# A change to a kernel

A Trainium2 kernel in Tile. Each change is traced through the code before it is run; then its result is given, and at the end why.

## The inputs

From the reference program:

~~~python
D_MODEL = 2048
BATCH = 1
SEQ = 256
DEPTH = 1
GDN_HEADS = 8
GDN_HEAD_DIM = 128
GDN_WIDTH = GDN_HEADS * GDN_HEAD_DIM
CONV_WIDTH = 4
GDN_CHUNK = 64
MOBA_HEADS = 8
MOBA_HEAD_DIM = 128
MOBA_WIDTH = MOBA_HEADS * MOBA_HEAD_DIM
MOBA_BLOCK = 256
MOBA_TOPK = 3
MOBA_QCHUNK = 128
NORM_EPS = 1e-6
NEG_INF = -1e30
SPLITS = (3 * GDN_WIDTH, GDN_WIDTH, GDN_HEADS, GDN_HEADS, 3 * MOBA_WIDTH, MOBA_WIDTH, D_MODEL, D_MODEL)
IN_WIDTH = 3 * GDN_WIDTH + GDN_WIDTH + 2 * GDN_HEADS + 3 * MOBA_WIDTH + MOBA_WIDTH + 2 * D_MODEL
D_MIX = D_MODEL
ROPE_THETA = 10000.0
RMS_EPS = 1e-6
NEG_INF_2 = -1e30
TINY = 1e-30
Q_BLOCK = 128
WIDTH_A = D_MIX // 2
HEAD_DIM_A = 128
N_HEADS_A = WIDTH_A // HEAD_DIM_A
N_KV_A = 2
GROUP_A = N_HEADS_A // N_KV_A
KV_A = N_KV_A * HEAD_DIM_A
CMP_BLOCK = 32
CMP_STRIDE = 16
CMP_HIDDEN = 256
SEL_BLOCK = 64
SEL_TOPK = 16
SEL_Q_CHUNK = 32
WIN_A = 512
FORCE_SCORE = 1e4
WIDTH_B = D_MIX - WIDTH_A
HEAD_DIM_B = 64
N_HEADS_B = WIDTH_B // HEAD_DIM_B
def setup_inputs(seed=0):
    out = dict(first_inputs(seed))
    for name, value in second_inputs(seed + 1).items():
        if name != "x":
            out[name + "_2"] = value
    return out
def setup_inputs(seed=0):
    import zlib
    import numpy as np
    out = dict(_drawn_inputs(seed))
    spreads = {}
    factors = {'cmp_k_w1_2': 3.62,
     'cmp_k_w2_2': 3.755,
     'cmp_k_pos_2': 8.0,
     'cmp_v_pos_2': 7.268,
     'sinks_2': 33.8,
     'norm_g_2': 8.0,
     'final_g_2': 32.793}
    for name, (base, spread) in spreads.items():
        noise = np.random.default_rng([zlib.crc32(name.encode()), seed]).standard_normal(out[name].shape)
        drawn = base * np.exp(spread * noise) if base else spread * noise
        out[name] = __import__('jax').numpy.asarray(drawn.astype(out[name].dtype))
    for name, factor in factors.items():
        out[name] = (out[name] * factor).astype(out[name].dtype)
    return out
~~~

## The kernel

This version passes the check below. Parts that the changes do not touch are left out, as marked.

~~~python
from contextlib import ExitStack
import numpy as np
import concourse.bass as bass
import concourse.tile as tile
from concourse import mybir
from concourse.masks import make_identity
F32 = mybir.dt.float32
F32R = mybir.dt.float32r
AF = mybir.ActivationFunctionType
ALU = mybir.AluOpType
AX = mybir.AxisListType
P = 128
S = 256
DM = 2048
NEG = -1e30
EPS = 1e-6
G_GQ, G_GK, G_GV, G_MQ, G_MK, G_MZ, G_GA, G_GB = 0, 4, 8, 12, 16, 20, 24, 32
W1_COLS = list(range(0, 3072, 256)) + list(range(4112, 6160, 256)) + list(range(7184, 12304, 256))
W1_TM = [3072, 3584, 6160, 6672]
# ... lines 20 to 26 stand in the diff
class Kernel:
    def __init__(self, ctx, tc, a):
        self.ctx, self.tc, self.nc, self.a = ctx, tc, tc.nc, a
        pool = lambda name, bufs, **k: ctx.enter_context(tc.tile_pool(name=name, bufs=bufs, reuse_waits="tile", **k))
        self.cp = pool("const", 1)
        self.rawp = pool("raw", 3)
        self.wtp = pool("wt", 6)
        self.bigp = pool("big", 2)
        self.hp = pool("act", 1)
        self.evp = pool("ev", 3)
        self.sp = pool("s1k", 8)
        self.pm = pool("pm", 4, space=bass.MemoryType.PSUM)
        self.ps = pool("ps", 4, space=bass.MemoryType.PSUM)
        self.uid = 0
        self.side = []
    def nm(self, s):
        self.uid += 1
        return f"{s}_{self.uid}"
    def t(self, pool, shape, tag, dt=F32, bufs=None):
        kw = {} if bufs is None else {"bufs": bufs}
        return pool.tile(shape, dt, name=self.nm(tag), tag=tag, **kw)
    def s1(self, shape=None):
        return self.t(self.sp, shape or [P, 256], "s1k")
    def main_ps(self):
        return self.t(self.pm, [P, 512], "mm")
    def side_ps(self):
        return self.t(self.ps, [P, 512], "sd")
    def pump(self, width=3):
        for g in list(self.side[:width]):
            try:
                next(g)
            except StopIteration:
                self.side.remove(g)
    def flush(self, gens=None):
        for g in list(self.side if gens is None else gens):
            while g in self.side:
                i = self.side.index(g)
                try:
                    next(self.side[i])
                except StopIteration:
                    self.side.remove(g)
    def load(self, W, g, i, pool=None, parts=1, n=256, eng=None, raw=None):
# ... lines 69 to 73 left out
        wt = (pool or self.wtp).tile([P, kk, 2 * n], F32R, name=self.nm("wt"), tag="wt") if not isinstance(pool, bass.AP) else \
# ... lines 75 to 95 left out
    def cm_group(self, W, g, x, order=(0, 1, 2, 3)):
        ps = [self.main_ps(), self.main_ps()]
        for i, kq in enumerate(order):
# ... lines 99 to 103 left out
    def tm_group(self, W, g, x, order=range(8), flush_at=None):
        ps = [self.main_ps(), self.main_ps()]
        for i, kq in enumerate(order):
# ... lines 107 to 113 left out
    def tm_half(self, wts, x, t):
        ps = self.main_ps()
        for i, wt in enumerate(wts):
            self.tm_mm(ps, wt, x(i * 2), t, i == 0, i == len(wts) - 1)
        return ps
    def evac(self, ps, out=None, pool=None, tag="evo", bufs=None):
        nc = self.nc
        tmp = self.t(self.evp, [P, 256], "tmp", bufs=2)
        nc.scalar.activation(tmp, ps[:, 256:512], AF.Copy)
        if out is None:
            out = self.t(pool or self.evp, [P, 256], tag, bufs=bufs)
        nc.vector.tensor_tensor(out, ps[:, 0:256], tmp, op=ALU.add)
        return out
    def split(self, src, hi, lo):
        nc = self.nc
        nc.scalar.activation(hi, src, AF.Copy)
# ... lines 130 to 138 stand in the diff
        nc = self.nc
        for k in range(4):
            nc.tensor.transpose(ps[:, k * P:(k + 1) * P], rows[:, k * P:(k + 1) * P], self.ident)
        self.split(ps.rearrange("p (k n) -> p k n", k=4), dst[:, :, t * P:(t + 1) * P], dst[:, :, S + t * P:S + (t + 1) * P])
    def block1(self):
        nc, tc, a, cp = self.nc, self.tc, self.a, self.cp
        W = a["w1"]
        xs = self.t(self.bigp, [P, 2, DM], "b16")
        wx = self.t(self.bigp, [P, 2, 2048], "b16", F32R)
        hT = self.t(self.hp, [P, 16, 512], "h", F32R)
        self.hT1 = hT
        hx = lambda k: hT[:, k:, :]
        es = ExitStack()
        gp = self.gp = es.enter_context(tc.tile_pool(name="gdn", bufs=1, reuse_waits="tile"))
# ... lines 153 to 158 left out
        self.exps = cp.tile([P, 2], F32, name="exps")
        nc.vector.memset(self.exps[:, 0:1], -0.5)
        nc.vector.memset(self.exps[:, 1:2], 0.5)
        wz = self.t(gp, [P, 512], "T", mybir.dt.bfloat16)
        nc.vector.memset(wz, 0.0)
        self.ident = cp.tile([P, P], F32, name="ident")
        make_identity(nc, self.ident)
        pre = [self.side_ps() for _ in range(4)]
        rh = self.t(gp, [4, 1024], "mv", F32R)
        rl = self.t(gp, [4, 512], "vs", F32R)
        nc.scalar.activation(rh, row, AF.Copy)
        nc.vector.tensor_tensor(rl, row[:, 0:512], rh[:, 0:512].bitcast(F32), op=ALU.subtract)
        for i in range(WARM):
            nc.tensor.matmul(pre[0], wz[:, 0:P], wz, start=True, stop=True)
        for c in range(4):
            sel = rh[:, 512 + c * P:512 + (c + 1) * P]
# ... lines 175 to 181 stand in the diff
                                           accum_out=ss2[:, 1:2])
            ss = self.t(self.evp, [P, 1], "ss1")
            nc.vector.tensor_tensor(ss, ss2[:, 0:1], ss2[:, 1:2], op=ALU.add)
            r = self.rstd(ss)
            for c in range(4):
                cs = slice(c * 512, (c + 1) * 512)
                nc.vector.scalar_tensor_tensor(xs[:, t, cs], xs[:, t, cs], r, pre[c], op0=ALU.mult, op1=ALU.mult)
                self.rows_T(xs[:, t, cs], t, hT[:, c * 4:c * 4 + 4, :], self.main_ps())
        norm(0)
        w0 = []
        for i in range(8):
            if i == X1_AT:
                load_x(1)
            raw = {3: lambda: self.t(cp, [P, CPK], "cpk")[:, 0:1024], 4: lambda: self.t(gp, [P, 1024], "zg")}.get(i, lambda: None)()
            w0.append(self.load(a["t1"], 0, i, wx[:, i - 6, :] if i > 5 else None, n=512, raw=raw,
                                eng=nc.gpsimd if i in ON_POOL else None))
        sm = self.sm = cp.tile([P, SM_N], F32, name="sm")
        nc.sync.dma_start(sm, a["sm"])
        self.zg = self.t(gp, [P, 2, 512], "zg")
        def zfin(ps, t):
            zs = self.t(gp, [P, 512], "T")
            nc.scalar.activation(zs, ps, AF.Silu)
            nc.vector.tensor_tensor(self.zg[:, t, :].rearrange("p (h e) -> p h e", h=4),
                                    zs.rearrange("p (h e) -> p h e", h=4),
                                    sm[:, None, SM_GNW:SM_GNW + 128].to_broadcast([P, 4, 128]), op=ALU.mult)
        zfin(self.tm_half(w0, hx, 0), 0)
        norm(1)
        zfin(self.tm_half(w0, hx, 1), 1)
        self.oaT = self.t(self.bigp, [P, 8, 512], "b16", F32R)
        self.obT = self.t(self.bigp, [P, 8, 512], "b16", F32R)
        sg = self.gdn_scalars(hT)
        last = []
        with es:
            for hp in range(4):
                qkv = []
                kq = [[self.t(gp, [P, 512], f"kq{c}{u}", F32R) for u in "hl"] for c in range(2)]
                for i, g in enumerate((G_GQ, G_GK, G_GV)):
                    ps = self.cm_group(W, g + hp, hx)
                    if hp == 0 and i == 0:
                        self.masks()
                        self.side.append(sg)
                    for c in range(2):
                        qkv.append(self.conv(ps[c], (i * 8) + hp * 2 + c, "qkv"[i] + str(c)))
                        if i < 2:
                            n = slice(256 - i * 256, 512 - i * 256)
                            self.split(qkv[-1], kq[c][0][:, n], kq[c][1][:, n])
                if hp == 2:
                    ps = self.tm_group(a["t1"], 1, hx)
                self.flush([sg] + last)
                if hp == 2:
# ... lines 232 to 234 left out
                last = [self.gdn_pair(hp, qkv, kq)]
                self.side += last
                ps = self.cm_group(W, G_MZ + hp, hx)
                zs = []
                for c in range(2):
                    z = self.evac(ps[c])
                    o = self.t(gp, [P, 256], "mz", bufs=2)
                    nc.scalar.activation(o, z, AF.Silu)
                    zs.append(o)
                if hp % 2 == 0:
                    ps = self.tm_group(a["t1"], 2 + hp // 2, hx)
                    mv = self.t(gp, [P, 2, 512], "mv")
                    for t in range(2):
                        nc.scalar.activation(mv[:, t, :], ps[t], AF.Copy)
                v = [mv[:, t, (hp % 2) * 256:(hp % 2) * 256 + 256] for t in range(2)]
                qk = []
                for i, g in enumerate((G_MQ, G_MK)):
                    ps = self.cm_group(W, g + hp, hx)
                    for c in range(2):
                        qk.append(self.evac(ps[c], pool=gp, tag=f"m{i}{c}"))
                last += [self.moba_pair(hp, qk, v, zs)]
                self.side += last[1:]
            self.sigx = tc.tile_pool(name="sig", bufs=8, side="right", reuse_waits="tile")
            self.sigp = self.sigx.__enter__()
            self.sig = {}
            self.gates(0)
            self.gates(1)
            self.flush()
# ... lines 263 to 269 stand in the diff
        self.tri, self.strict, self.ones = cg[:, 0:128], cg[:, 128:256], cg[:, 256:288]
# ... lines 271 to 277 stand in the diff
        hT = self.hT1
        for b, G in enumerate((G_GA, G_GB)):
            ps = self.cm_group(self.a["w1"], G + j, lambda k: hT[:, k:, :])
            for ct in range(2):
                z = self.evac(ps[ct])
                s = self.t(self.sigp, [P, 256], "sig")
                nc.scalar.activation(s, z, AF.Sigmoid)
                self.sig[j, b, ct] = s
    def conv(self, ps, ch, tag):
        nc = self.nc
        x = self.evac(ps)
        w = self.sm[:, SM_CONV + ch * 4:SM_CONV + ch * 4 + 4]
        y = self.s1()
        nc.vector.tensor_scalar(y, x, w[:, 3:4], None, op0=ALU.mult)
        for d in (1, 2, 3):
            nc.vector.scalar_tensor_tensor(y[:, d:], x[:, :256 - d], w[:, 3 - d:4 - d], y[:, d:], op0=ALU.mult, op1=ALU.add)
# ... lines 294 to 296 left out
    def thin(self, name, n, hT, wt, bs, t4):
        nc = self.nc
        raw = self.t(self.rawp, [P, 16 * n], "raw")
        nc.sync.dma_start(raw, self.a[name])
        r3 = raw.rearrange("p (k c) -> p k c", k=16)
        nc.scalar.activation(wt[:, :, 0:n], r3, AF.Copy)
        nc.vector.tensor_tensor(wt[:, :, n:2 * n], r3, wt[:, :, 0:n].bitcast(F32), op=ALU.subtract)
        yield
        ps = self.side_ps()
        for k in range(16):
            nc.tensor.matmul(ps[0:2 * n, :], wt[:, k, :], hT[:, k, :], start=(k == 0), stop=(k == 15))
        nc.scalar.activation(bs, ps[0:2 * n, :], AF.Copy)
        yield
        pt = self.side_ps()
        for i in range(4):
            nc.tensor.transpose(pt[:, i * 2 * n:(i + 1) * 2 * n], bs[:, i * P:(i + 1) * P], self.ident[0:2 * n, 0:2 * n])
        nc.scalar.activation(t4, pt[:, 0:8 * n].rearrange("p (a b) -> p a b", a=4), AF.Copy)
        nc.vector.tensor_tensor(t4[:, 0:2, :], t4[:, 0:2, :], t4[:, 2:4, :], op=ALU.add)
        return t4
    def gdn_scalars(self, hT):
        nc, gp, sm = self.nc, self.gp, self.sm
        t4 = yield from self.thin("ba", 16, hT, self.t(gp, [P, 16, 32], "mv", F32R), self.t(gp, [32, 512], "ob"),
                                   gp.tile([P, 4, 32], F32, name="ba4"))
        ba = gp.tile([P, 2, 16], F32, name="ba_v")
        nc.vector.tensor_tensor(ba, t4[:, 0:2, 0:16], t4[:, 0:2, 16:32], op=ALU.add)
# ... lines 322 to 351 left out
        ps = self.side_ps()
# ... lines 353 to 359 left out
    def gdn_pair(self, hp, qkv, kq):
        zg = self.zg
        nc, gp = self.nc, self.gp
        ident = self.ident
# ... lines 364 to 367 left out
        for c in range(2):
            for s_ in (qkv[c], qkv[2 + c]):
                sq = self.s1()
# ... lines 371 to 409 left out
        vs = self.t(gp, [P, 4, P], "vs")
# ... lines 411 to 414 left out
        for c in range(2):
            kh, kl = kq[c]
            pk, pk1 = self.side_ps(), self.side_ps()
# ... lines 418 to 439 left out
        B = self.t(gp, [32, 16, 16], "B")
# ... lines 441 to 448 left out
        tmp = self.t(gp, [32, 64], "fs", bufs=1)
# ... lines 450 to 543 left out
        po = self.side_ps()
        ob = self.t(gp, [P, 2, 2, P], "ob")
        so = self.t(gp, [P, 2, 2], "so", bufs=2)
        jk = self.t(gp, [P, P], "ojk", bufs=1)
# ... lines 548 to 576 left out
    def moba_pair(self, hp, qk, v, zs):
        nc, gp = self.nc, self.gp
        sc = float(P) ** -0.5
        yield
        for c in range(2):
# ... lines 582 to 586 left out
            Pm = self.t(gp, [P, 384], "mP")
# ... lines 588 to 593 left out
            PT = self.t(gp, [P, 384], "PT", bufs=1)
            nc.scalar.activation(PT, pT[:, 0:384], AF.Copy)
            yield
            po = self.side_ps()
# ... lines 598 to 603 left out
    def softmax384(self, pS, Pm, mask, sc, pool, init=None, sink=None):
        nc = self.nc
        mx = self.t(pool, [P, 2], "mx", bufs=2)
        den = self.t(pool, [P, 2], "den", bufs=2)
        segs = ((0, 128), (128, 384))
        for t, (lo, hi) in enumerate(segs):
            nc.vector.tensor_tensor_reduce(Pm[:, lo:hi], pS[:, lo:hi], mask[:, lo:hi], 1.0, NEG if init is None else init,
                                           op0=ALU.add, op1=ALU.max, accum_out=mx[:, t:t + 1])
        nc.vector.tensor_scalar(mx, mx, -sc, None, op0=ALU.mult)
        for t, (lo, hi) in enumerate(segs):
            nc.scalar.activation(Pm[:, lo:hi], Pm[:, lo:hi], AF.Exp, bias=mx[:, t:t + 1], scale=sc,
                                 accum_out=den[:, t:t + 1])
        if sink is not None:
            se = self.t(pool, [P, 2], "se", bufs=2)
# ... lines 618 to 620 left out
        for t, (lo, hi) in enumerate(segs):
            nc.vector.tensor_scalar(Pm[:, lo:hi], Pm[:, lo:hi], den[:, t:t + 1], None, op0=ALU.mult)
    def merge(self):
        nc, tc, a = self.nc, self.tc, self.a
        self.mp = self.ctx.enter_context(tc.tile_pool(name="act2", bufs=2, reuse_waits="tile"))
        self.mT = [self.t(self.mp, [P, 8, 512], "m", F32R) for _ in range(2)]
        for j in range(8):
            ua = []
            for b, (w, o) in enumerate(((a["wa"], self.oaT), (a["wb"], self.obT))):
                ps = self.cm_group(w, j, lambda k: o[:, k:, :], order=(0, 1))
                for ct in range(2):
                    u = self.evac(ps[ct])
                    s = self.sig[j, b, ct]
                    nc.vector.tensor_tensor(s, u, s, op=ALU.mult)
                    if b:
# ... lines 636 to 639 left out
                        self.split(s0, m[:, 0:256], m[:, 256:512])
            if j < 6:
                self.gates(j + 2)
    def out1(self):
        nc, tc, a = self.nc, self.tc, self.a
        self.sigx.__exit__(None, None, None)
        mx = lambda k: self.mT[k // 8][:, k % 8:, :]
        y = self.t(self.bigp, [P, 2, DM], "b16")
        x1 = self.t(self.bigp, [P, 2, DM], "b16")
# ... lines 649 to 655 stand in the diff
        for c in range(8):
            nc.gpsimd.tensor_copy(ng[c][:, 0:1], self.mT[1][:, 7, 511:512].bitcast(F32))
            nc.gpsimd.dma_start(ng[c], a["ng"][c * 256:(c + 1) * 256].partition_broadcast(P))
        sq = [self.t(self.bcp, [P, 4], "sq", bufs=2) for _ in range(2)]
        h2T = self.t(self.hp, [P, 16, 512], "h", F32R)
        jk = self.t(self.bcp, [P, 512], "jk", mybir.dt.bfloat16)
        def fin(ps, t, g):
            c = slice(g * 512, (g + 1) * 512)
            nc.scalar.activation(jk, ps, AF.Square, accum_out=sq[t][:, g:g + 1])
            nc.vector.tensor_tensor(y[:, t, c], ps, pw[:, c], op=ALU.mult)
        early = (1, 3, 5, 7)
        def post(t):
# ... lines 668 to 674 stand in the diff
                nc.scalar.activation(jk, x1[:, t, c], AF.Square, accum_out=s4[:, q:q + 1])
                for i in early:
                    if i // 2 == q:
                        c = slice(i * 256, (i + 1) * 256)
                        nc.gpsimd.tensor_tensor(y[:, t, c], x1[:, t, c], ng[i], op=ALU.mult)
            ss = self.t(self.evp, [P, 1], "ss1")
            nc.vector.tensor_reduce(ss, s4, AX.X, ALU.add)
            r = self.rstd(ss)
            for q in range(8):
                c = slice(q * 256, (q + 1) * 256)
                if q in early:
                    nc.scalar.activation(y[:, t, c], y[:, t, c], AF.Copy, scale=r)
                else:
                    nc.vector.scalar_tensor_tensor(y[:, t, c], x1[:, t, c], r, ng[q], op0=ALU.mult, op1=ALU.mult)
                if q % 2:
                    self.rows_T(y[:, t, (q - 1) * 256:(q + 1) * 256], t, h2T[:, q * 2 - 2:q * 2 + 2, :], self.side_ps())
# ... lines 691 to 694 left out
        self.wx = self.tc.tile_pool(name="wx", bufs=2, reuse_waits="tile")
        self.wxp = self.wx.__enter__()
        w, x = self.wtp, self.wxp
        wts = [self.load(a["wo"], 3, i, x if i in (4, 5) else w, 2, n=512) for i in range(8)]
        for t in range(2):
            fin(self.tm_half(wts, mx, t), t, 3)
            post(t)
        self.h2T = h2T
    def block2(self):
        nc, tc, a, sm = self.nc, self.tc, self.a, self.sm
        W, hT = a["w2"], self.h2T
        hx = lambda k: hT[:, k:, :]
# ... lines 707 to 739 stand in the diff
        ps = self.cm_group(W, G_KCA, hx)
        for h in range(2):
            self.rope(self.evac(ps[h]), 128, ck["k"][:, h, :])
        ps = self.cm_group(W, G_VCA, hx)
        for h in range(2):
            self.evac(ps[h], ck["v"][:, h, :])
        ps = self.cm_group(W, G_KVB, hx)
        kr = self.s1()
        self.rope(self.evac(ps[0]), 64, kr)
        for hk in range(2):
            for half in range(2):
                nc.scalar.activation(self.kd[half * 64:half * 64 + 64, hk, :], kr[hk * 64:hk * 64 + 64, :], AF.Copy)
        vT = self.evac(ps[1])
        pv = self.side_ps()
        for t in range(2):
            nc.tensor.transpose(pv[:, t * P:(t + 1) * P], vT[:, t * P:(t + 1) * P], self.ident)
        nc.scalar.activation(self.vb, pv[:, 0:256].rearrange("p (t n) -> p t n", t=2), AF.Copy)
        comp = self.compress(F, ck, w2)
        self.side.append(comp)
        def z_heads(g):
            ps = self.cm_group(W, g, hx)
            out = []
            for c in range(2):
                z = self.evac(ps[c])
                zs = self.t(ap, [P, 256], "zg", bufs=4)
                nc.scalar.activation(zs, z, AF.Silu)
                out.append(zs)
            return out
        def q_heads(g):
            ps = self.cm_group(W, g, hx)
            out = []
# ... lines 771 to 793 stand in the diff
        last = []
        for p in range(4):
            zs = z_heads(G_ZB + p)
            qs = q_heads(G_QB + p)
            self.flush(last)
            last = [self.heads_b(p, qs, zs, y2b)]
            self.side += last
            if p in (0, 1):
                next(kg)
        y2a = None
        for p in range(4):
            zs = z_heads(G_ZA + p)
            qs = q_heads(G_QA + p)
            if p == 0:
                self.flush([comp])
                y2a = self.t(self.mp, [P, 8, 512], "m", F32R)
            self.flush(last)
            last = [self.heads_a(p, qs, zs, y2a)]
            self.side += last
        self.y2 = (y2a, y2b)
# ... lines 814 to 820 stand in the diff
            nc.scalar.activation(sw[b + hd:b + dh, :], x[b:b + hd, :], AF.Copy)
        nc.vector.tensor_tensor(sw, sw, sin, op=ALU.mult)
        nc.vector.tensor_tensor(out, x, cos, op=ALU.mult)
        nc.vector.tensor_tensor(out, out, sw, op=ALU.add)
    def compress(self, F, ck, w2):
        nc, ap, a, sm = self.nc, self.ap, self.a, self.sm
        for kind in ("k", "v"):
            pos = sm[:, SM_PK:SM_PK + 32] if kind == "k" else sm[:, SM_PV:SM_PV + 32]
# ... lines 829 to 834 left out
            pc = self.side_ps()
            for i in range(8):
                raw = self.t(self.rawp, [P, 1024], "raw")
                nc.sync.dma_start(raw, a["cw1" + kind][i])
                for j in range(4):
                    nc.tensor.matmul(pc[j * 32:j * 32 + 32, 0:256], F[:, i * 4 + j, :], raw[:, j * 256:(j + 1) * 256],
# ... lines 841 to 843 left out
            c = self.s1()
            nc.scalar.activation(c, pc[:, 0:256], AF.Copy)
            yield
            pt = self.side_ps()
            for e in range(2):
                nc.tensor.transpose(pt[:, e * P:(e + 1) * P], c[:, e * P:(e + 1) * P], self.ident)
            hs = self.s1([P, 2, 32])
            nc.vector.tensor_reduce(hs, pt[:, 0:256].rearrange("p (e g m) -> p e m g", e=2, g=4), AX.X, ALU.add)
            nc.scalar.activation(hs, hs, AF.Silu)
            yield
            pk = self.side_ps()
# ... lines 855 to 867 stand in the diff
        sc = float(P) ** -0.5
        cau3, cmpm = self.cau3, self.cmpm
        Ps = []
        yield
        for c in range(2):
# ... lines 873 to 884 stand in the diff
                    (sA[:, 0:128], 0, cau3[:, 0:128], NEG), (sC[:, 0:16], 528, cmpm[:, 16:32], -1e29),
                    (sC[:, 16:272], 544, cau3[:, 128:384], NEG), (sB[:, 0:256], 272, cau3[:, 0:256], NEG))
            outs = []
            for i, (s, o, m, init) in enumerate(segs):
                dst = Pm[:, o:o + s.shape[1]]
                outs.append(dst)
                nc.vector.tensor_tensor_reduce(dst, s, m, 1.0, init, op0=ALU.add, op1=ALU.max, accum_out=mx[:, i:i + 1])
            nc.vector.tensor_scalar(mx, mx, -sc, None, op0=ALU.mult)
            for i, dst in enumerate(outs):
                nc.scalar.activation(dst, dst, AF.Exp, bias=mx[:, i:i + 1], scale=sc, accum_out=den[:, i:i + 1])
            nc.vector.tensor_scalar(den, den, 1e-30, None, op0=ALU.max)
            nc.vector.reciprocal(den, den)
            nc.vector.tensor_tensor(den.rearrange("p (t b) -> p t b", t=2), den.rearrange("p (t b) -> p t b", t=2),
                                    self.gate[:, :, h * 3:h * 3 + 3], op=ALU.mult)
            for i, dst in enumerate(outs):
                nc.vector.tensor_scalar(dst, dst, den[:, i:i + 1], None, op0=ALU.mult)
# ... lines 901 to 909 stand in the diff
            for i, o in enumerate((144, 544, 0, 400)):
                tr(tA[:, i * P:(i + 1) * P], Pm[:, o:o + P], self.ident)
# ... lines 912 to 937 stand in the diff
        Ps, PTs = [], []
        yield
        for c in range(2):
            ct = p * 2 + c
            hk = ct // 4
            q = qs[c]
            pS = [self.side_ps() for _ in range(2)]
            for i, r in enumerate(halves):
# ... lines 946 to 960 stand in the diff
                for i in range(3):
                    nc.tensor.transpose(pT[:, i * P:(i + 1) * P], Ps[c][:, half, i * P:(i + 1) * P], self.ident)
                nc.scalar.activation(PT[:, half, :], pT[:, 0:384], AF.Copy)
            yield
        for c in range(2):
            ct = p * 2 + c
            vh = slice(ct // 4 * 64, ct // 4 * 64 + 64)
            po = self.side_ps()
            PT = PTs[c]
            for i, r in enumerate(halves):
# ... lines 971 to 977 stand in the diff
    def out2(self):
# ... lines 979 to 995 stand in the diff
                nc.vector.tensor_reduce(ss, sq[t], AX.X, ALU.add)
                r = self.rstd(ss)
                for q in range(4):
                    c = slice(q * 512, (q + 1) * 512)
                    if q == 1:
                        nc.scalar.activation(x1[:, t, c], x1[:, t, c], AF.Copy, scale=r)
                    else:
                        nc.vector.tensor_scalar(x1[:, t, c], x1[:, t, c], r, None, op0=ALU.mult)
# ... lines 1004 to 1008 left out
        self.attx.__exit__(None, None, None)
        with tc.tile_pool(name="wx2", bufs=2, reuse_waits="tile") as x:
            w = self.wtp
            wts = [self.load(a["wo2"], 3, i, x if i in (4, 5) else w, 2, n=512) for i in range(8)]
            for t in range(2):
                fin(self.tm_half(wts, yx, t), t, 3)
# ... lines 1015 to 1020 left out
def pack(inputs):
    f = {k: np.asarray(v) for k, v in inputs.items()}
    def wtiles(w, cols):
        kq = w.shape[0] // 512
        out = np.empty((len(cols), kq, P, 4, 256), np.float32)
        for i, c in enumerate(cols):
            out[i] = w[:, c:c + 256].reshape(kq, 4, P, 256).transpose(0, 2, 1, 3)
        return out.reshape(len(cols), kq, P, 1024)
    def ttiles(ws):
        return np.stack([w.reshape(8, 2, P, 512).transpose(0, 2, 1, 3).reshape(8, P, 1024) for w in ws])
    d = {}
    d["x"] = np.ascontiguousarray(f["x"].reshape(S, DM))
    d["w1"] = wtiles(f["w_in"][0], W1_COLS)
    d["t1"] = ttiles([f["w_in"][0][:, c:c + 512] for c in W1_TM])
    d["t2"] = ttiles([np.concatenate([f["w_in_2"][0][:, 1792:2048], f["w_in_2"][0][:, 2304:2560]], 1)])
    d["ba"] = np.ascontiguousarray(f["w_in"][0][:, 4096:4112].reshape(16, P, 16).transpose(1, 0, 2).reshape(P, 256))
    j = np.arange(P)
    rows = lambda v: np.broadcast_to(v.reshape(1, -1), (P, v.size))
    sm = np.zeros((P, SM_N), np.float32)
# ... lines 1040 to 1047 left out
    f32 = lambda m: m.astype(np.float32)
    le = j[:, None] <= j[None, :]
    cau = np.where(j[None, :] <= j[:, None], 0.0, NEG)
    z = np.zeros((P, P))
    d["c0"] = f32(np.concatenate([cau, z, cau], 1))
    parts = [f32(le), f32(j[:, None] > j[None, :]), np.ones((P, 32)), f32(j[:, None] // 16 == j[None, :] // 16)]
    parts.append(f32(j[:, None] // 32 == j[None, :] // 32))
    parts.append(f32(j[:, None] % 32 // 16 == j[None, :32] // 16))
    for m in (16, 32):
        parts += [f32(j[:, None] % (2 * m) < m), f32(j[:, None] % (2 * m) >= m)]
    d["cg"] = f32(np.concatenate(parts, 1))
    d["wa"] = wtiles(f["w_branch_a"][0], range(0, DM, 256))
    d["wb"] = wtiles(f["w_branch_b"][0], range(0, DM, 256))
    d["wo"] = ttiles(np.split(f["w_out"][0], 4, 1))
    d["wo2"] = ttiles(np.split(f["w_out_2"][0], 4, 1))
    d["w2"] = wtiles(f["w_in_2"][0], W2_COLS)
    d["ga"] = np.ascontiguousarray(f["w_in_2"][0][:, 3584:3608].reshape(16, P, 24).transpose(1, 0, 2).reshape(P, 384))
    d["pre"] = np.concatenate([f["pre_norm_w"].reshape(4, 512), np.kron(np.eye(4, dtype=np.float32), np.ones((1, P), np.float32))], 1)
    d["ng"] = f["norm_g_2"].reshape(DM)
    d["post"] = f["post_norm_w"].reshape(DM)
    d["fin"] = f["final_g_2"].reshape(DM)
    for n in ("k", "v"):
        d["cw1" + n] = np.ascontiguousarray(f[f"cmp_{n}_w1_2"][0].reshape(8, 4, P, 256).transpose(0, 2, 1, 3).reshape(8, P, 1024))
        d["cw2" + n] = np.ascontiguousarray(f[f"cmp_{n}_w2_2"][0].reshape(2, P, P).transpose(1, 0, 2))
    parts = []
    for dh in (128, 64):
        inv = np.float32(10000.0) ** (-np.arange(0, dh, 2, dtype=np.float32) / np.float32(dh))
# ... lines 1075 to 1081 stand in the diff
        parts.append(np.where((16 * c + 31 <= t + b) & (c < 15), 0.0, NEG))
    d["c2"] = f32(np.concatenate(parts, 1))
    return d
def kernel(**inputs):
    import concourse.bacc as _bacc
    import concourse.tile as _tile
    from concourse.bass_utils import run_bass_kernel_spmd as _run
    nc = _bacc.Bacc("TRN2", target_bir_lowering=False, num_devices=1)
    arrays, args = {}, {}
    for name, arr in pack(inputs).items():
        arr = np.ascontiguousarray(arr)
        arrays[f"in_{name}_dram"] = arr
        args[name] = nc.dram_tensor(f"in_{name}_dram", arr.shape, mybir.dt.from_np(arr.dtype), kind="ExternalInput").ap()
    args["out"] = nc.dram_tensor("out_0_dram", (S, DM), F32, kind="ExternalOutput").ap()
    with _tile.TileContext(nc) as tc:
        with ExitStack() as ctx:
            Kernel(ctx, tc, args).run()
    r = _run(nc, [arrays], core_ids=[0])
    return r.results[0]["out_0_dram"].reshape(1, S, DM)
~~~

## The check

Each version is built for the chip and then run in the instruction-level simulator with its race detector on. The run must end, and the outputs must be finite and agree with the reference within bounds. A version can fail by a data race, a semaphore race, a deadlock, NaN or inf, wrong values, a read of memory that it has not written, or a refusal by the build. The simulator fills memory that was never written with NaN and refuses most reads of bytes that still belong to an earlier tile. Tile gives a tile its slot at its first write; tiles of one tag take their slots in the order in which the code first writes them, while other ready work may be reordered; a deadlock over slots is found when the kernel is built.

## Change 1, to the kernel above

~~~diff
--- before.py
+++ after.py
@@ -20,7 +20,7 @@
 G_QA, G_KCA, G_VCA, G_KSA, G_KWA, G_ZA, G_QB, G_KVB, G_ZB = 0, 4, 5, 6, 7, 8, 12, 16, 17
 W2_COLS = list(range(0, 1792, 256)) + [2048] + list(range(2560, 3584, 256)) + list(range(3608, 5912, 256))
 SM_CONV, SM_ALOG, SM_DT, SM_GNW, SM_SINK, SM_PK, SM_PV, SM_N = 0, 96, 104, 112, 240, 256, 288, 320
-CPK, CG_N = 1440, 580
+CPK, CG_N = 1696, 580
 WARM = 4
 X1_AT = 4
 ON_POOL = (0, 2, 4)
@@ -130,9 +130,9 @@
         nc.vector.tensor_tensor(lo, src, hi.bitcast(F32), op=ALU.subtract)
     def rstd(self, ss):
         nc = self.nc
-        v = self.t(self.evp, [P, 1], "rs_v")
+        v = self.t(self.evp, [P, 1], "rs_v", bufs=2)
         nc.vector.tensor_scalar(v, ss, 1.0 / DM, EPS, op0=ALU.mult, op1=ALU.add)
-        r = self.t(self.evp, [P, 1], "rs_r")
+        r = self.t(self.evp, [P, 1], "rs_r", bufs=2)
         nc.gpsimd.tensor_tensor(r, v, self.exps[:, 0:1], op=ALU.pow)
         return r
     def rows_T(self, rows, t, dst, ps):
@@ -175,7 +175,7 @@
             nc.tensor.matmul(pre[c], sel, rh[:, 0:512], start=True, stop=False)
             nc.tensor.matmul(pre[c], sel, rl, start=False, stop=True)
         def norm(t):
-            ss2 = self.t(self.evp, [P, 2], "ss2")
+            ss2 = self.t(self.evp, [P, 2], "ss2", bufs=2)
             j0, j1 = (self.t(gp, [P, 1024], u, mybir.dt.bfloat16) for u in ("U", "ob"))
             nc.scalar.activation(j0, xs[:, t, 0:1024], AF.Square, accum_out=ss2[:, 0:1])
             nc.vector.scalar_tensor_tensor(j1, xs[:, t, 1024:2048], 1.0, xs[:, t, 1024:2048], op0=ALU.mult, op1=ALU.mult,
@@ -263,7 +263,7 @@
     def masks(self):
         nc, cp, a = self.nc, self.cp, self.a
         cg = self.t(cp, [P, CPK], "cpk")
-        c0 = cp.tile([P, 384], F32, name="c0")
+        c0 = cg[:, CG_N:CG_N + 384]
         for o in (cg, c0):
             nc.gpsimd.tensor_copy(o[:, 0:1], self.zg[:, 0, 0:1])
         nc.sync.dma_start(cg[:, 0:CG_N], a["cg"])
@@ -271,7 +271,7 @@
         self.bd, self.bd32, self.bd16, self.half = cg[:, 288:416], cg[:, 416:544], cg[:, 544:576], cg[:, 576:580]
         nc.sync.dma_start(c0, a["c0"])
         self.cau3 = c0
-        self.strict_r = cp.tile([P, P], F32R, name="strict_r")
+        self.strict_r = self.gp.tile([P, P], F32R, name="strict_r")
         nc.scalar.activation(self.strict_r, self.strict, AF.Copy)
     def gates(self, j):
         nc = self.nc
@@ -649,7 +649,8 @@
         self.x1 = x1
         for t in range(2):
             nc.gpsimd.dma_start(x1[:, t, :], a["x"][t * P:(t + 1) * P, :])
-        self.bcp = self.ctx.enter_context(tc.tile_pool(name="bc", bufs=1, reuse_waits="tile"))
+        self.bcx = tc.tile_pool(name="bc", bufs=1, side="right", reuse_waits="tile")
+        self.bcp = self.bcx.__enter__()
         pw = self.t(self.bcp, [P, DM], "bc")
         nc.gpsimd.dma_start(pw, a["post"].partition_broadcast(P))
         ng = [self.s1() for _ in range(8)]
@@ -668,7 +669,7 @@
             ss = self.t(self.evp, [P, 1], "ss1")
             nc.vector.tensor_reduce(ss, sq[t], AX.X, ALU.add)
             r = self.rstd(ss)
-            s4 = self.t(self.evp, [P, 4], "ss4")
+            s4 = self.t(self.evp, [P, 4], "ss4", bufs=2)
             for q in range(4):
                 c = slice(q * 512, (q + 1) * 512)
                 nc.vector.scalar_tensor_tensor(x1[:, t, c], y[:, t, c], r, x1[:, t, c], op0=ALU.mult, op1=ALU.add)
@@ -707,33 +708,35 @@
         c2 = self.t(self.cp, [P, CPK], "cpk")
         nc.scalar.dma_start(c2, a["c2"])
         self.rp = {128: (c2[:, 0:256], c2[:, 256:512]), 64: (c2[:, 512:768], c2[:, 768:1024])}
-        self.wm3, self.cmpm = c2[:, 1024:1408], c2[:, 1408:1440]
-        kv = self.t(self.bigp, [P, 4096], "b16")
-        self.Kall = kv[:, 0:1056].rearrange("p (h n) -> p h n", h=2)
-        vsw = kv[:, 1056:2080].rearrange("p (t n) -> p t n", t=2)
-        self.vs, self.vw = vsw[:, :, 0:256], vsw[:, :, 256:512]
-        self.vc = kv[0:16, 2080:2336]
-        self.kd = kv[:, 2336:2848].rearrange("p (h n) -> p h n", h=2)
-        self.vb = kv[:, 2848:3104].rearrange("p (t n) -> p t n", t=2)
-        self.pc = kv[0:16, 3104:3616].rearrange("p (h n) -> p h n", h=2)
-        self.gate = kv[:, 3616:3664].rearrange("p (t n) -> p t n", t=2)
-        self.sk = kv[:, 3664:3680]
+        self.cau3, self.wm3, self.cmpm = c2[:, 1024:1408], c2[:, 1280:1664], c2[:, 1664:1696]
+        vt = self.t(self.bigp, [P, 4096], "b16", F32R)
+        self.V = vt[:, 0:2048].rearrange("p (u t n) -> p u t n", u=2, t=2)
+        self.PTl = vt[:, 2048:3584].rearrange("p (c n) -> p c n", c=2)
+        self.C = vt[0:96, 3584:4096].rearrange("p (c n) -> p c n", c=2)
         w, x = self.wtp, self.wxp
         wts = [self.load(a["t2"], 0, i, x if i in (4, 5) else w, 2, n=512) for i in range(8)]
         for t in range(2):
-            nc.scalar.activation(vsw[:, t, :], self.tm_half(wts, hx, t), AF.Copy)
+            self.split(self.tm_half(wts, hx, t), self.V[:, 0, t, :], self.V[:, 1, t, :])
         self.wx.__exit__(None, None, None)
+        self.bcx.__exit__(None, None, None)
         self.attx = tc.tile_pool(name="att", bufs=1, reuse_waits="tile")
         ap = self.ap = self.attx.__enter__()
+        self.K = self.t(ap, [P, 2, 2, 528], "k", F32R)
+        self.vc = self.t(ap, [96, 256], "vc", F32R)
+        nc.scalar.activation(self.vc, c2[0:96, 0:256], AF.Copy, scale=0.0)
+        self.gate = self.t(ap, [P, 2, 24], "gate")
+        cs = self.t(self.mp, [P, 4096], "m")
+        self.kd = cs[:, 3264:3776].rearrange("p (h n) -> p h n", h=2)
+        self.vb = cs[:, 3776:4032].rearrange("p (t n) -> p t n", t=2)
+        self.sk = cs[:, 4032:4048]
         nc.vector.tensor_scalar(self.sk, sm[:, SM_SINK:SM_SINK + 16], 8.0, None, op0=ALU.mult)
-        cs = self.t(self.mp, [P, 4096], "m")
         F = cs[:, 0:1024].rearrange("p (n m) -> p n m", n=32)
         w2 = {"k": cs[:, 1024:1280].rearrange("p (e n) -> p e n", e=2), "v": cs[:, 1280:1536].rearrange("p (e n) -> p e n", e=2)}
         ck = {"k": cs[:, 1536:2048].rearrange("p (h n) -> p h n", h=2), "v": cs[:, 2048:2560].rearrange("p (h n) -> p h n", h=2)}
         t4g = cs[:, 3072:3264].rearrange("p (a b) -> p a b", a=4)
         y2b = self.t(self.mp, [P, 8, 512], "m", F32R)
         for n in ("k", "v"):
-            nc.gpsimd.tensor_copy(w2[n][:, 0, 0:1], self.vw[:, 1, 0:1])
+            nc.gpsimd.tensor_copy(w2[n][:, 0, 0:1], self.V[:, 1, 1, 0:1].bitcast(F32))
             nc.gpsimd.dma_start(w2[n], a["cw2" + n])
         for h in range(2):
             nc.gpsimd.memset(F[:, :, h * 16 + 15:h * 16 + 16], 0.0)
@@ -771,23 +774,29 @@
             for c in range(2):
                 q = self.s1()
                 self.rope(self.evac(ps[c]), 128 if g < G_QB else 64, q)
+                if g < G_QB:
+                    q2 = self.t(ap, [P, 2, 256], "qa", F32R, bufs=2)
+                    self.split(q, q2[:, 0, :], q2[:, 1, :])
+                    q = q2
                 out.append(q)
             return out
         def kgroups():
             ps = self.cm_group(W, G_KSA, hx)
             for h in range(2):
-                self.rope(self.evac(ps[h]), 128, self.Kall[:, h, 272:528])
+                ks = self.s1()
+                self.rope(self.evac(ps[h]), 128, ks)
+                self.split(ks, self.K[:, 0, h, 272:528], self.K[:, 1, h, 272:528])
             yield
             ps = self.cm_group(W, G_KWA, hx)
             for h in range(2):
                 kw = self.s1()
                 self.rope(self.evac(ps[h]), 128, kw)
-                nc.scalar.activation(self.Kall[:, h, 0:128], kw[:, 128:256], AF.Copy)
-                nc.scalar.activation(self.Kall[:, h, 128:256], kw[:, 0:128], AF.Copy)
+                self.split(kw[:, 128:256], self.K[:, 0, h, 0:128], self.K[:, 1, h, 0:128])
+                self.split(kw[:, 0:128], self.K[:, 0, h, 128:256], self.K[:, 1, h, 128:256])
             self.side.append(gates())
             yield
         def gates():
-            t4 = yield from self.thin("ga", 24, hT, self.t(ap, [P, 16, 48], "PAB", F32R), cs[0:48, 2560:3072], t4g)
+            t4 = yield from self.thin("ga", 24, hT, vt[:, 2048:2816].rearrange("p (k c) -> p k c", k=16), cs[0:48, 2560:3072], t4g)
             nc.vector.tensor_tensor(self.gate, t4[:, 0:2, 0:24], t4[:, 0:2, 24:48], op=ALU.add)
             nc.scalar.activation(self.gate, self.gate, AF.Sigmoid)
         kg = kgroups()
@@ -814,7 +823,7 @@
     def rope(self, x, dh, out):
         nc = self.nc
         cos, sin = self.rp[dh]
-        sw = self.t(self.ap, [P, 256], "sw")
+        sw = self.s1()
         hd = dh // 2
         for b in range(0, P, dh):
             nc.scalar.activation(sw[b:b + hd, :], x[b + hd:b + dh, :], AF.Copy)
@@ -855,13 +864,15 @@
             if kind == "k":
                 for e in range(2):
                     nc.tensor.matmul(pk[:, 0:32], w2["k"][:, e, :], hs[:, e, :], start=(e == 0), stop=(e == 1))
-                nc.scalar.activation(self.Kall[:, :, 256:272], pk[:, 0:32].rearrange("p (h c) -> p h c", h=2), AF.Copy)
+                self.split(pk[:, 0:32].rearrange("p (h c) -> p h c", h=2), self.K[:, 0, :, 256:272], self.K[:, 1, :, 256:272])
             else:
                 for h in range(2):
                     for e in range(2):
                         nc.tensor.matmul(pk[0:16, h * P:(h + 1) * P], hs[:, e, h * 16:(h + 1) * 16], w2["v"][:, e, :],
                                          start=(e == 0), stop=(e == 1))
-                nc.scalar.activation(self.vc, pk[0:16, 0:256], AF.Copy)
+                for r in (0, 64):
+                    nc.scalar.activation(self.vc[r:r + 16, :], pk[0:16, 0:256], AF.Copy)
+                nc.vector.tensor_tensor(self.vc[32:48, :], pk[0:16, 0:256], self.vc[0:16, :].bitcast(F32), op=ALU.subtract)
             yield
     def heads_a(self, p, qs, zs, y2a):
         nc, ap = self.nc, self.ap
@@ -873,12 +884,12 @@
             h = p * 2 + c
             hk = h // 4
             q = qs[c]
-            K = self.Kall[:, hk, :]
             sA, sB, sC = self.side_ps(), self.side_ps(), self.side_ps()
-            nc.tensor.matmul(sA[:, 0:272], q[:, 0:128], K[:, 128:400], start=True, stop=True)
-            nc.tensor.matmul(sB[:, 0:256], q[:, 128:256], K[:, 0:256], start=True, stop=True)
-            nc.tensor.matmul(sC[:, 0:272], q[:, 128:256], K[:, 256:528], start=True, stop=True)
-            Pm = self.t(ap, [P, 800], "Pm", bufs=3)
+            for o, qt, k in ((sA[:, 0:272], slice(0, 128), slice(128, 400)), (sB[:, 0:256], slice(128, 256), slice(0, 256)),
+                             (sC[:, 0:272], slice(128, 256), slice(256, 528))):
+                for n, (u, w) in enumerate(((0, 0), (0, 1), (1, 0))):
+                    nc.tensor.matmul(o, q[:, u, qt], self.K[:, w, hk, k], start=(n == 0), stop=(n == 2))
+            Pm = self.t(ap, [P, 800], "Pm", bufs=2)
             mx = self.t(ap, [P, 6], "mxa", bufs=2)
             den = self.t(ap, [P, 6], "dena", bufs=2)
             segs = ((sA[:, 128:144], 128, cmpm[:, 0:16], -1e29), (sA[:, 144:272], 144, cau3[:, 0:128], NEG),
@@ -901,9 +912,9 @@
             Ps.append(Pm)
             yield
         yield
-        for c in range(2):
-            h = p * 2 + c
-            hk = h // 4
+        PT = [self.t(ap, [P, 2, 768], "PT", F32R), self.PTl]
+        C = self.C
+        for c in range(2):
             Pm = Ps[c]
             tA, tB = self.side_ps(), self.side_ps()
             tr = nc.tensor.transpose
@@ -912,26 +923,31 @@
             for i, o in enumerate((672, 272)):
                 tr(tB[:, i * P:(i + 1) * P], Pm[:, o:o + P], self.ident)
             for i, o in enumerate((128, 528)):
-                tr(tB[0:16, 256 + i * P:256 + (i + 1) * P], Pm[:, o:o + 16], self.ident)
-            AB = self.t(ap, [P, 768], "PAB")
-            A, B = AB[:, 0:512], AB[:, 512:768]
-            nc.scalar.activation(A, tA, AF.Copy)
-            nc.vector.tensor_copy(B, tB[:, 0:256])
-            C = self.pc[:, c, :]
-            nc.scalar.activation(C, tB[0:16, 256:512], AF.Copy)
-            yield
-            vs, vw, vc = self.vs, self.vw, self.vc
-            po = self.side_ps()
-            vh = slice(hk * P, (hk + 1) * P)
-            nc.tensor.matmul(po[:, 0:256], vs[:, 0, vh], A[:, 0:256], start=True, stop=False)
-            nc.tensor.matmul(po[:, 0:256], vw[:, 0, vh], A[:, 256:512], start=False, stop=False)
-            nc.tensor.matmul(po[:, 0:256], vc[:, vh], C, start=False, stop=False)
-            nc.tensor.matmul(po[:, 128:256], vs[:, 1, vh], B[:, 0:128], start=False, stop=False)
-            nc.tensor.matmul(po[:, 128:256], vw[:, 1, vh], B[:, 128:256], start=False, stop=True)
-            o = self.t(ap, [P, 256], "o")
-            nc.vector.tensor_tensor(o, po[:, 0:256], zs[c], op=ALU.mult)
+                tr(tB[0:32, 256 + i * P:256 + (i + 1) * P], Pm[:, o:o + 32], self.ident)
+            self.split(tA, PT[0][:, c, 0:512], PT[1][:, c, 0:512])
+            self.split(tB[:, 0:256], PT[0][:, c, 512:768], PT[1][:, c, 512:768])
+            tC = tB[0:32, 256:512]
+            for r in (0, 32):
+                nc.scalar.activation(C[r:r + 32, c, :], tC, AF.Copy)
+            nc.vector.tensor_tensor(C[64:96, c, :], tC, C[0:32, c, :].bitcast(F32), op=ALU.subtract)
+            yield
+        yield
+        hk = p // 2
+        vs, vw = slice(hk * P, (hk + 1) * P), slice(256 + hk * P, 256 + (hk + 1) * P)
+        po = self.side_ps()
+        p3 = po.rearrange("p (c n) -> p c n", c=2)
+        nc.tensor.matmul(p3, self.vc[:, vs], C, start=True, stop=False)
+        for n, (u, w) in enumerate(((0, 0), (1, 0), (0, 1))):
+            nc.tensor.matmul(p3, self.V[:, u, 0, vs], PT[w][:, :, 0:256], start=False, stop=False)
+            nc.tensor.matmul(p3, self.V[:, u, 0, vw], PT[w][:, :, 256:512], start=False, stop=False)
+            nc.tensor.matmul(p3[:, :, 128:256], self.V[:, u, 1, vs], PT[w][:, :, 512:640], start=False, stop=False)
+            nc.tensor.matmul(p3[:, :, 128:256], self.V[:, u, 1, vw], PT[w][:, :, 640:768], start=False, stop=(n == 2))
+        for c in range(2):
+            h = p * 2 + c
+            o = self.s1()
+            nc.vector.tensor_tensor(o, p3[:, c, :], zs[c], op=ALU.mult)
             self.split(o, y2a[:, h, 0:256], y2a[:, h, 256:512])
-            yield
+        yield
     def heads_b(self, p, qs, zs, y2b):
         nc, ap, sm = self.nc, self.ap, self.sm
         halves = [slice(0, 64), slice(64, 128)]
@@ -946,15 +962,16 @@
                 nc.tensor.matmul(pS[i][:, 0:128], q[r, 0:128], self.kd[r, hk, 0:128], start=True, stop=True)
             for i, r in enumerate(halves):
                 nc.tensor.matmul(pS[i][:, 128:384], q[r, 128:256], self.kd[r, hk, :], start=True, stop=True)
-            Pm = self.t(ap, [P, 2, 384], "Pm", bufs=3)
+            Pm = self.t(ap, [P, 2, 384], "Pm", bufs=2)
             Ps.append(Pm)
             for i in range(2):
                 h = ct * 2 + i
                 self.softmax384(pS[i], Pm[:, i, :], self.wm3, 0.125, ap, init=self.sk[:, h:h + 1],
                                 sink=sm[:, SM_SINK + h:SM_SINK + h + 1])
             yield
-        for c in range(2):
-            PT = self.t(ap, [P, 2, 384], "Pm", bufs=3)
+        PTp = self.t(ap, [P, 2, 2, 384], "PT")
+        for c in range(2):
+            PT = PTp[:, c, :, :]
             PTs.append(PT)
             for half in range(2):
                 pT = self.side_ps()
@@ -971,7 +988,7 @@
                 nc.tensor.matmul(po[r, 0:256], self.vb[:, 0, vh], PT[:, i, 0:256], start=True, stop=False)
             for i, r in enumerate(halves):
                 nc.tensor.matmul(po[r, 128:256], self.vb[:, 1, vh], PT[:, i, 256:384], start=False, stop=True)
-            o = self.t(ap, [P, 256], "o")
+            o = self.s1()
             nc.vector.tensor_tensor(o, po[:, 0:256], zs[c], op=ALU.mult)
             self.split(o, y2b[:, ct, 0:256], y2b[:, ct, 256:512])
             yield
@@ -979,17 +996,16 @@
         nc, tc, a = self.nc, self.tc, self.a
         x1, y2 = self.x1, self.y2
         yx = lambda k: y2[k // 8][:, k % 8:, :]
-        fg = self.t(self.bcp, [P, DM], "bc")
+        fg = self.t(self.hp, [P, 8192], "h")[:, 0:DM]
         nc.gpsimd.tensor_copy(fg[:, 0:1], self.gate[:, 1, 0:1])
         nc.gpsimd.dma_start(fg, a["fin"].partition_broadcast(P))
-        sq = [self.t(self.bcp, [P, 8], "sq", bufs=2) for _ in range(2)]
-        jk = self.t(self.bcp, [P, 512], "jk", mybir.dt.bfloat16)
+        sq = [self.t(self.evp, [P, 8], "sq8", bufs=2) for _ in range(2)]
         def fin(ps, t, g):
             for h in range(2):
                 c = slice(g * 512 + h * 256, g * 512 + h * 256 + 256)
                 yy = self.t(self.evp, [P, 256], "evo")
                 nc.vector.tensor_tensor(yy, ps[:, h * 256:h * 256 + 256], x1[:, t, c], op=ALU.add)
-                nc.scalar.activation(jk[:, 0:256], yy, AF.Square, accum_out=sq[t][:, g * 2 + h:g * 2 + h + 1])
+                nc.scalar.activation(self.s1(), yy, AF.Square, accum_out=sq[t][:, g * 2 + h:g * 2 + h + 1])
                 nc.vector.tensor_tensor(x1[:, t, c], yy, fg[:, c], op=ALU.mult)
             if g == 3:
                 ss = self.t(self.evp, [P, 1], "ss1")
@@ -1075,7 +1091,7 @@
         ang = (np.arange(S, dtype=np.float32)[:, None] * inv[None, :]).astype(np.float32)
         c, s = np.cos(ang).T, np.sin(ang).T
         parts += [np.tile(np.concatenate([c, c], 0), (P // dh, 1)), np.tile(np.concatenate([-s, s], 0), (P // dh, 1))]
-    parts += [cau, np.where(j[None, :] > j[:, None], 0.0, NEG), cau]
+    parts += [cau, z, cau, np.where(j[None, :] > j[:, None], 0.0, NEG), cau]
     t = np.arange(P)[:, None]
     c = np.arange(16)[None, :]
     for b in (0, P):
~~~

### Trace

1. The hunks in order.
- `CPK` 1440→1696 (tag `cpk`).
- `rs_v`, `rs_r`, `ss2`, `ss4` drop to two buffers.
- `masks`: `c0` becomes columns 580:964 of `cg`; `strict_r` moves to the `gdn` pool.
- `out1`: pool `bc` goes to the right side and is closable.
- `block2`: `kv` becomes the F32R tile `vt` (`V`, `PTl`, `C`); `K`, `vc`, `gate` go to `att`; `kd`, `vb`, `sk` go to `cs` (tag `m`).
- `q_heads`, `kgroups`, `compress`: hi/lo splits; `qa` has two buffers; `gates` weights sit in `PTl` columns.
- `rope`: `sw` from `s1k`.
- `heads_a`: three-term products, stacked 96-row `vc`/`C`, one `po` for both heads.
- `heads_b`: `Pm` two buffers, `PTp` in tag `PT`.
- `out2`: `fg` in tag `h`, `sq8` in `ev`, scratch from `s1k`.
- `pack`: two more 128-column masks.

2. Constants. `c2` holds 1024 rope columns, then `cau, z, cau, j>, cau` (640), then 2×16, which is 1696. `cau3` = 1024:1408 is `cau, z, cau`; `wm3` = 1280:1664 is `cau, j>, cau`, as the old array was; `cmpm` = 1664:1696. In `masks`, `cg` covers 0:580 and `c0` 580:964, each with its own DMA; columns past 964 are not read in the printed lines. `c2` reuses the single `cpk` slot, and `cg` and its mask views belong to block 1, whose last generators are flushed before. `strict_r` is created within `with es`, where `gdn` is open. These agree.

3. Does `cs` die too early now that it holds `kd`, `vb`, `sk`? Tag `m` has two slots: `mT[0]`, `mT[1]`, `cs`, `y2b`, `y2a`. So `y2a` needs the slot of `cs`. The call for `y2a` precedes `self.flush(last)`, which would emit whatever is left of `heads_b(3)`, a reader of `vb`. The slot, however, is taken at the first write, and that is the `split` in `heads_a(0)`, created after the flush. Ranges: F 0:1024, w2 to 1536, ck to 2560, `bs` to 3072, `t4g` to 3264, `kd` to 3776, `vb` to 4032, `sk` to 4048: disjoint. The first write of `cs` (`sk`) comes before any of `y2b`. No cycle follows.

4. `vt` in tag `b16`: `V` 2048, `PTl` 1536, `C` 512, sum 4096, the size of the old `kv`. The `gates` weights take 2048:2816 = 16×48. Could `heads_a` overwrite them between the write and the matmul? `gates` joins `side` at p=1 of the `heads_b` loop and needs about three steps; the groups of p=2 and p=3 pump it long before `heads_a(0)`. The pump lines themselves are left out, but `gate` already had to be ready by the same order.

5. `vc` and `C`. `vc` is zeroed on 96 rows by `scale=0.0` from finite cosines. Then rows 0:16 and 64:80 get hi, and 32:48 get `pk - hi`. `C` rows 0:32 and 32:64 get hi, 64:96 get lo. The products are hi·hi, lo·hi, hi·lo. Rows 16:32 of each block meet zero weights; are they finite? They come from `Pm[:, 144:160]` and `Pm[:, 544:560]`, both written by segments. Each subtraction takes one PSUM and one SBUF input, so the two-SBUF-input quadrant hazard does not arise. Starts 0, 32, 64 are quadrant starts.

6. Accumulation in `po`. The first matmul with `start=True` covers all 2×256 columns, one 2 KiB bank; the later ones add to the full halves or to columns 128:256 of each. The Trainium skill's PSUM page says that a first matmul clears bits for the whole bank; there is only one here, so nothing is lost. Layout: offsets 144, 544 are selected block 0 for q0, q1; 0, 400 window block 0; 672 and 272 block 1 for q1. `V` slices 0:256 and 256:512 match. `hk = p // 2` equals (2p+c)//4 for p=0 (0), p=1 (0), p=3 (1). The score terms pair q hi with K hi and lo, and q lo with K hi, all three adding up in one bank for each of `sA`, `sB` and `sC`.

7. `K` coverage: 0:256 from the two window splits, 256:272 from `compress`, 272:528 from the selected splits, in both u. `comp` is flushed before `heads_a`, and both `kgroups` steps run at p=0 and p=1. No unwritten byte is read.

8. Slots. `qa`: `q_heads(p)` writes two, whose slots belong to p-1. `heads_a(p-1)` reads them by its third step, and `z_heads(p)` plus `q_heads(p)` run eight weight steps first, with the pump in left-out lines. `PT` single: each generator is flushed before the next starts, and `heads_a(0)` follows the flush of `heads_b(3)`. `PTp` is 1536 floats, like 2×768. `Pm`: two per generator, and `heads_b` no longer takes a third. `s1k`: live at once in `heads_b` are up to four q, one `sw`, one `ks`/`o` and one or two from `compress`, at most eight, with transients short. `zg` four: two generations. These close, `qa` on pump cadence.

9. Space with `att` open, bytes per partition. const 32+512+6784+1280 = 8608; raw 12288; wt 49152; b16 32768; h 32768; ev 5120 plus small tiles about 416; s1k 8192; act2 32768: 182080. att: K 8448, vc 1024, gate 192, Pm 6400, PT 6144, qa 4096, zg 4096, small tiles about 320: 30720. Sum 212800 against about 208 KiB. It fits with almost nothing to spare, if no left-out line adds a tag. In `out1`: 182080 + bc 9280 + wx 16384 = 207744. The `gdn` stage gains 512 and loses 1024.

10. Pool closing: `bc` is alone on the right after `sigx` exits; `wx` and `att` are on the left; `wx` then `bcx` close after `post(1)` is emitted. `bcp` is not used afterwards in printed code.

11. `out2`: `fg` [P,8192] F32 matches the 32768 bytes of `h`, and waits for the block 2 readers of `h2T`, all emitted before. Its copy reads `gate` while `att` is open. The Square output into a fresh `s1k` tile is [P,256] like `yy`.

12. Forecast. No printed line yields a fault. The riskiest new access is `kd`/`vb`/`sk` in `cs` under `y2a`, closed by `self.flush(last)` before the first `heads_a` write. Remaining risk lies in the very narrow space margin and the unseen pump cadence. A pass is expected.

Verdict before the run: it passes the check (chance of passing: 80 in 100).

### Result

The version passed the check.

## Why change 1 passed

A near version deadlocked:

~~~text
DeadlockException: Deadlock detected!
Tile PT_1606_9331 (needed by I-9334, InstActivation from kernel.py::302) is waiting for a slot of tag 'PT' of pool 'att' (bufs=1); all of that tag's slots are held by PT_1589_9257.
Tile zg_1686_9777 (needed by I-9778, InstActivation from kernel.py::768) is waiting for a slot of tag 'zg' of pool 'att' (bufs=4); all of that tag's slots are held by zg_1535_8961, zg_1624_9460, zg_1627_9466, zg_1683_9771.
Tile evo_1709_9912 (needed by I-9913, InstTensorTensor from kernel.py::125) is waiting for a slot of tag 'evo' of pool 'ev' (bufs=3); all of that tag's slots are held by evo_1642_9569, evo_1646_9582, evo_1685_9775.
[cut]
~~~

From that version to this one:

~~~diff
--- before.py
+++ after.py
@@ -797,5 +797,5 @@
             yield
         def gates():
-            t4 = yield from self.thin("ga", 24, hT, self.t(ap, [P, 16, 48], "PT", F32R), cs[0:48, 2560:3072], t4g)
+            t4 = yield from self.thin("ga", 24, hT, vt[:, 2048:2816].rearrange("p (k c) -> p k c", k=16), cs[0:48, 2560:3072], t4g)
             nc.vector.tensor_tensor(self.gate, t4[:, 0:2, 0:24], t4[:, 0:2, 24:48], op=ALU.add)
             nc.scalar.activation(self.gate, self.gate, AF.Sigmoid)
~~~

The tightest place is tag `PT` of pool `att`, which has one slot. In this version only `heads_b` (`PTp`) and `heads_a` (`PT[0]`) allocate from it. `self.flush(last)` emits all of one generator before the next is added, so each release depends only on earlier-emitted work.

The near version also took the `gates` weights from `PT`. The diff shows that; in the message `PT_1606_9331`, needed by an activation, waits while `PT_1589_9257` holds the only slot. `gates` joins `side` during p=1, beside an unfinished `heads_b`. The waiter is `thin`'s weight copy, which by count stands at line 302, and the holder is likely `PTp`.

The closing edge is likely tag `sd`. `thin`'s `side_ps` matmul needs those weights, while the later `pT` or `po` tiles of `heads_b`, needed before `PTp` is released, follow it in that tag's first-write order. The list is cut and does not print this edge. The `zg` and `evo` waits look like consequences.

`vt[:, 2048:2816]` belongs to a tile already holding its slot, and `heads_b` never touches it. No slot wait remains there. In the kernel before the change, `gates` used tag `PAB`, which `heads_b` did not use. The deciding rule, slots granted in first-write order, comes from the stated checker rules; the message shows only which tiles wait and which hold the slots.

On a chip. No chip run of this version is shown, and a pass in the simulator leaves that open.

The trace in hindsight. Steps 4 and 8 decide it together. Step 8 finds `PT` shared only by generators flushed in turn, and step 4 notes that the `gates` weights now lie in `PTl`; neither asks what a `PT` slot for them would have done. The space sums recount: 182080 + 30720 = 212800, which is only just within about 208 KiB, and 207744 in `out1`. Step 4's timing and step 8's `qa` cadence rest on the left-out pump lines, and the `s1k` count of eight is an estimate. The pass settles that the build finds the space and no slot cycle, and that the run's values agree within bounds.

To carry over. When a scratch tile moves to a single-slot tag, check whether another generator still in flight holds that slot and needs, for its release, tiles of a second shared tag written after the waiter's own.
